# A change to a kernel

A Trainium2 kernel in Tile. Each change is traced through the code before it is run; then its result is given, and at the end why.

## The inputs

From the reference program:

~~~python
D_MODEL = 1024
BATCH = 1
SEQ = 1024
DEPTH = 2
DEC_BATCH = 8
DEC_SEQ = 4
PAST_LEN = 8192
PAGE_SIZE = 128
N_AB_LAYERS = (DEPTH + 1) // 2
N_C_LAYERS = DEPTH // 2
S5_WIDTH = D_MODEL // 2
S5_GROUP_CH = 16
S5_GROUPS = S5_WIDTH // S5_GROUP_CH
S5_STATE = 64
RET_HEADS = 4
RET_DK = (D_MODEL // 2) // RET_HEADS
RET_DV = RET_DK
RET_QK = RET_HEADS * RET_DK
RET_WIDTH = RET_HEADS * RET_DV
RET_CHUNK = 128
HG_EXPAND = 128
HG_HEADS = D_MODEL // HG_EXPAND
HG_DK = HG_EXPAND
HG_DV = D_MODEL // HG_HEADS
HG_QF = HG_HEADS * HG_DK
HG_WIDTH = HG_HEADS * HG_DV
HG_CHUNK = 16
D_FF = 2816
CONV_W = 3
AB_IN = S5_WIDTH + 2 * RET_QK + 2 * RET_WIDTH
C_IN = 2 * HG_QF + 2 * HG_WIDTH
NORM_EPS = 1e-6
ROPE_BASE = 10000.0
kernel_name = 'hybrid_s5_retention_hgrn2_convffn_step'
F32 = jnp.float32
~~~

The reference program's inputs, by name, type and shape:

~~~text
x_prompt: float32 [1, 1024, 1024]
x_sample: float32 [8, 4, 1024]
state_s5_re: float32 [1, 8, 32, 64]
state_s5_im: float32 [1, 8, 32, 64]
state_ret: float32 [1, 8, 4, 128, 128]
state_hgrn: float32 [1, 8, 8, 128, 128]
state_ffn_conv: float32 [2, 8, 2, 2816]
pos_sample: int32 [8]
norm_mix: float32 [2, 1024]
norm_ffn: float32 [2, 1024]
norm_final: float32 [1024]
w_in_ab: float32 [1, 1024, 2560]
s5_lam_re: float32 [1, 32, 64]
s5_lam_im: float32 [1, 32, 64]
s5_log_dt: float32 [1, 32]
s5_b_re: float32 [1, 32, 64, 16]
s5_b_im: float32 [1, 32, 64, 16]
s5_c_re: float32 [1, 32, 16, 64]
s5_c_im: float32 [1, 32, 16, 64]
s5_d: float32 [1, 32, 16]
s5_glu_w: float32 [1, 512, 512]
s5_glu_b: float32 [1, 512]
w_out_ab: float32 [1, 1024, 1024]
w_in_c: float32 [1, 1024, 4096]
hg_lb_logits: float32 [2, 1024]
hg_norm_w: float32 [1, 128]
w_out_c: float32 [1, 1024, 1024]
ffn_w_gate: float32 [2, 1024, 2816]
ffn_w_up: float32 [2, 1024, 2816]
ffn_conv_w: float32 [2, 3, 2816]
ffn_conv_b: float32 [2, 2816]
ffn_w_down: float32 [2, 2816, 1024]
~~~

## The kernel

This version passes the check below. Parts that the changes do not touch are left out, as marked.

~~~python
import math
from contextlib import ExitStack
import numpy as np
import concourse.bass as bass
import concourse.tile as tile
from concourse import mybir
from concourse._compat import with_exitstack
F32 = mybir.dt.float32
F32R = mybir.dt.float32r
I32 = mybir.dt.int32
U8 = mybir.dt.uint8
AF = mybir.ActivationFunctionType
OP = mybir.AluOpType
# ... lines 14 to 16 left out
SEQ = 1024
NB, TS = 8, 4
NS = NB * TS
NT = SEQ + NS
KD = D // 128
CH = ((0, 384), (384, 768), (768, NT))
DFF = 2816
NF = DFF // 128
GRP = 4
_CUTS = [0] + list(range(NF % GRP or GRP, NF + 1, GRP))
GROUPS = [list(range(a, b)) for a, b in zip(_CUTS, _CUTS[1:])]
RH, HH = 4, 8
SG, SH, SP, ST = 32, 16, 64, 8
NCK = SEQ // ST
EPS = 1e-6
# ... lines 32 to 42 stand in the diff
    for name, n in items:
        table[name] = (at, at + n)
        at += n
    return at
NVEC = _layout(VEC, [("nm0", 8), ("nm1", 8), ("nf0", 8), ("nf1", 8), ("nl", 8), ("glub", 4),
                     ("cw0", 3 * NF), ("cw1", 3 * NF), ("cb0", NF), ("cb1", NF), ("hgn", 1),
                     ("lb0", 8), ("lb1", 8), ("lre", SG), ("lim", SG), ("ldt", SG), ("d", SG)])
NCST = _layout(CST, [("decs", RH * NS), ("qdecs", RH * NS),
                     ("kdec", RH), ("kdecs", RH), ("inv", 1), ("sgn", 1), ("tpos", NS), ("bm", NB)])
# ... lines 52 to 59 left out
class Trunk:
    def __init__(self, ctx, tc, I, O):
        self.tc, self.nc, self.I, self.O = tc, tc.nc, I, O
# ... lines 63 to 65 left out
        self.wp = ctx.enter_context(tc.tile_pool(name="wp", bufs=2))
# ... lines 67 to 86 left out
        self.sacc = self.const.tile([128, NT], F32, name="sacc")
        self.rstd = self.const.tile([128, NT], F32, name="rstd")
    def nm(self, s):
        self.uid += 1
        return f"{s}_{self.uid}"
# ... lines 92 to 97 left out
    def row(self, s, dt=F32):
        return self.arena.tile([128, NT], dt, tag="row", name=self.nm(s))
    def acc(self):
        return self.psp.tile([128, 384], F32, tag="acc", name=self.nm("acc"), bufs=4)
    def misc(self, shape=(128, 512)):
        return self.psp.tile(list(shape), F32, tag="misc", name=self.nm("misc"), bufs=4)
    def tmp(self, s="t", dt=F32):
        return self.tp.tile([128, 384], dt, tag="tmp", name=self.nm(s))
    def recorded(self, fn):
        nc, ops = self.nc, []
        class Engine:
            def __init__(self, eng):
                self.eng = eng
            def __getattr__(self, name):
                return lambda *a, **k: ops.append(lambda: getattr(self.eng, name)(*a, **k))
# ... lines 113 to 118 left out
    def job(self, fn, ap=None, n=1024):
        self.jobs.append((fn, ap, n))
    def fetch(self, ap, n, rows=False):
        nc = self.nc
        if rows:
            hi, lo = self.row("whr", F32R), self.row("wlr", F32R)
        else:
            hi = self.wp.tile([128, 1024], F32R, tag="whi", name=self.nm("whi"))
            lo = self.wp.tile([128, 1024], F32R, tag="wlo", name=self.nm("wlo"))
        todo = []
        for c in range(0, n, 512):
            raw = self.wp.tile([128, 512], F32, tag="raw", name=self.nm("raw"))
            s = slice(c, c + 512)
            nc.sync.dma_start(raw, ap[:, s])
            def conv(raw=raw, s=s, eng=self.lo_eng):
                nc.scalar.activation(hi[:, s], raw, AF.Copy)
                eng.tensor_tensor(lo[:, s], raw, hi[:, s].bitcast(F32), OP.subtract)
            todo.append(conv)
        return (hi, lo), todo
    def at(self, dt, fn):
        self.seq += 1
        self.side.append(((self.now if self.base is None else self.base) + dt, self.seq, fn))
        self.side.sort(key=lambda x: x[:2])
# ... lines 142 to 144 left out
    def chain(self, t, steps):
        for dt, fn in steps:
            t += dt
            self.at(t, fn)
    def flush(self):
        self.run_side(None)
    def run_side(self, until):
        while self.side and (until is None or self.side[0][0] <= until):
# ... lines 153 to 155 left out
    def run_jobs(self):
# ... lines 157 to 166 left out
        def drain(todo):
            while todo:
                todo.pop(0)()
        self.begin, self.drain = begin, drain
        for i, (fn, ap, n) in enumerate(jobs):
# ... lines 172 to 174 left out
            while i not in got:
# ... lines 176 to 178 left out
            if nxt < len(wj) and not got:
                td = begin()
                for t in (0.7, 1.1):
                    self.at(t, lambda td=td: td and td.pop(0)())
            fn(w)
        self.jobs = []
    def mm1(self, ps, w, act, k, o, c0, c1, first, last):
        hi, lo = w
        ah, al = act[k]
        for p, (a, b) in enumerate(((hi, ah), (hi, al), (lo, ah))):
# ... lines 189 to 203 left out
    def split(self, src, c0, c1, pair, scale=None, defer=0.0):
        nc = self.nc
        hi, lo = pair
        h, l = hi[:, c0:c1], lo[:, c0:c1]
# ... lines 208 to 211 left out
        def rest():
            if scale is None:
                nc.vector.tensor_tensor(l, src, h.bitcast(F32), OP.subtract)
            else:
                nc.vector.scalar_tensor_tensor(l, src, scale, h.bitcast(F32), OP.mult, OP.subtract)
        self.later(defer, rest)
    def later(self, dt, fn):
        if dt:
            self.at(dt, fn)
        else:
            fn()
    def stat(self, k, src, c0, c1, eng, defer):
# ... lines 224 to 226 left out
        else:
            sq = self.tmp("sq")
            nc.scalar.activation(sq[:, :c1 - c0], src, AF.Square)
            self.later(defer, lambda: eng.tensor_tensor(self.sacc[:, c0:c1], self.sacc[:, c0:c1],
# ... lines 231 to 236 left out
    def rms1(self, ones, sq):
        nc = self.nc
        n = sq.shape[1]
# ... lines 240 to 245 left out
        return sq, self.tmp("rb")[:, :n], ps
# ... lines 247 to 255 left out
    def prep_chunk(self, k, src, c0, c1, hx, wname, eng=None):
        defer = 0.0 if eng else P["prep"]
# ... lines 258 to 261 left out
        self.stat(k, src, c0, c1, eng or self.nc.gpsimd, defer)
        if k == KD - 1 and eng is None:
            self.at(P["stats"], lambda: self.stats_done(c0, c1))
    def rnd(self, out, x, scale):
        nc = self.nc
        nc.vector.tensor_scalar(out, x, scale, MAGIC, OP.mult, OP.add)
        nc.vector.tensor_scalar(out, out, MAGIC, None, OP.subtract)
    def exp(self, out, x, n):
        nc = self.nc
        a, b, c, d = (self.tmp("ex")[:, :n] for i in range(4))
        ti = self.tmp("exi", I32)[:, :n]
        nc.vector.tensor_scalar(a, x, -87.0, 88.0, OP.max, OP.min)
        nc.vector.tensor_scalar(b, a, 1.0 / math.log(2.0), MAGIC, OP.mult, OP.add)
        nc.vector.tensor_scalar(c, b, MAGIC, None, OP.subtract)
# ... lines 276 to 282 left out
        nc.vector.tensor_scalar(ti, b.bitcast(I32), 23, None, OP.logical_shift_left)
        nc.vector.tensor_scalar(ti, ti, 127 << 23, None, OP.add)
        nc.vector.tensor_tensor(out, d, ti.bitcast(F32), OP.mult)
    def sincos(self, sin, cos, a, n):
        nc = self.nc
        k, kh, r, m = (self.tmp("sc")[:, :n] for i in range(4))
        two_pi = 2.0 * math.pi
# ... lines 290 to 293 left out
        nc.vector.tensor_tensor(k, k, kh, OP.subtract)
# ... lines 295 to 303 left out
        nc.vector.tensor_scalar(k, r, math.pi / 2, None, OP.add)
        nc.vector.tensor_scalar(m, k, math.pi, -two_pi, OP.is_gt, OP.mult)
# ... lines 306 to 310 left out
    def layer0(self):
        tc, nc, I, O = self.tc, self.nc, self.I, self.O
# ... lines 313 to 316 left out
        def start():
            self.lo_eng = nc.gpsimd
            self.tp = es.enter_context(tc.tile_pool(name="tpA", bufs=TPA))
            self.hp = es.enter_context(tc.tile_pool(name="hpA", bufs=2))
            self.s5 = es.enter_context(tc.tile_pool(name="s5p", bufs=1))
            self.cst = self.hp.tile([128, NCST], F32, name="cst", tag="cst", bufs=1)
            self.sample_setup()
        def first():
            W, xt = [], {}
            def x_in(*ks):
                for k in ks:
                    xt[k] = self.row("x0")
                    nc.sync.dma_start(xt[k], I["x"][k])
            def w_in(rt):
                hi, lo = (self.wp.tile([128, 1024], F32R, tag=t, name=self.nm(t)) for t in ("whi", "wlo"))
                W.append((hi, lo))
                for c in range(0, 1024, 512):
                    raw = self.wp.tile([128, 512], F32, tag="raw", name=self.nm("raw"))
                    nc.sync.dma_start(raw, I["w_ab"][rt][:, c:c + 512])
                    yield
                    nc.vector.tensor_copy(hi[:, c:c + 512], raw)
                    nc.gpsimd.tensor_tensor(lo[:, c:c + 512], raw, hi[:, c:c + 512].bitcast(F32), OP.subtract)
# ... lines 339 to 351 left out
            for k in range(KD):
# ... lines 353 to 363 left out
                for ci, (c0, c1) in enumerate(CH):
                    self.prep_chunk(k, xt[k][:, c0:c1], c0, c1, hx, "nm0", nc.vector if ci == 2 else nc.gpsimd)
                    play(P["set"])
# ... lines 367 to 375 left out
                c0, c1 = CH[ci]
                self.u_evac(us[t], None if i < 2 else p[:, :c1 - c0], c0, c1)
            for t in range(2):
                self.u_store(us[t], t)
            todo = self.begin()
# ... lines 381 to 406 stand in the diff
        for h in range(RH):
            R = {}
            def v_job(w, h=h, R=R):
                self.v_tile(w, hx, R)
                self.retention(h, R, yret, P["retL"] if h == RH - 1 else P["ret"])
            self.job(lambda w, R=R: self.rot_tile(w, hx, R, "q"), I["w_ab"][4 + h])
            self.job(lambda w, R=R: self.rot_tile(w, hx, R, "k"), I["w_ab"][8 + h])
            self.job(v_job, I["w_ab"][12 + h])
        es2 = ExitStack()
        gy, gs, ys, X, hn = {}, {}, {}, {}, {}
        def open2():
# ... lines 418 to 422 left out
            for h in range(RH):
                ys[4 + h] = tuple(self.pp.tile([128, NT], F32R, tag="p", name=self.nm("ys")) for _ in range(2))
                if h < RH - 1:
                    self.at(0.3 + 0.7 * h, lambda h=h: self.split(yret[h], 0, NT, ys[4 + h]))
        def open3():
# ... lines 428 to 430 left out
            for r in range(4):
                yl = self.pp.tile([128, NT], F32, tag="p", name=self.nm("yl"))
# ... lines 433 to 437 left out
                self.at(0.5 + 1.0 * r, lambda r=r, yl=yl: gelu(r, yl))
        def gelu(r, yl):
# ... lines 440 to 443 left out
            self.at(0.7, lambda: self.split(gy[r], 0, NT, gs[r]))
        for h in range(RH):
            if h == RH - 1:
                self.job(open2)
            self.job(lambda w, h=h: self.gate_tile(w, hx, yret[h], ys.get(4 + h)), I["w_ab"][16 + h])
        self.job(open3)
        def half(w, ks, mp, last):
# ... lines 451 to 457 left out
        def glu(w, mp):
            for i in range(2):
                m = 2 * mp + i
                ys[m] = tuple(self.pp.tile([128, NT], F32R, tag="p", name=self.nm("ys")) for _ in range(2))
                def evac(ci, ps, c0, c1, m=m):
                    t = self.tmp("sg")
# ... lines 464 to 468 left out
        for mp in range(4):
            self.job(lambda w, mp=mp: half(w, range(4, 8), mp, False), I["w_oab"][4 + mp])
        for mp in range(2):
            self.job(lambda w, mp=mp: glu(w, mp), I["w_glu"][mp])
        for mp in range(4):
            self.job(lambda w, mp=mp: half(w, range(4), mp, True), I["w_oab"][mp])
        self.job(lambda: es2.close())
# ... lines 476 to 499 left out
    def u_store(self, us, rt):
        nc = self.nc
        up = us[:, :SEQ].rearrange("p (j c) -> p j c", j=ST)
        d = self.uD[rt].rearrange("p (j c) -> p j c", c=136)
        sm = us[:, SEQ:].rearrange("p (t b) -> p t b", t=TS)
        for j0, o, os_ in ((0, 8, 0), (4, 0, 128)):
            nc.sync.dma_start(d[:, j0:j0 + 4, o:o + 128], up[:, j0:j0 + 4])
            nc.sync.dma_start(d[:, j0:j0 + 4, os_:os_ + NB], sm)
    def s5_setup(self):
        nc, sp = self.nc, self.s5
        n = SG
        def small(s):
            return sp.tile([128, n], F32, name=s, tag=s)
        dt, mag, ang, sn, cs = (small(s) for s in ("s_dt", "s_mag", "s_ang", "s_sn", "s_cs"))
# ... lines 514 to 517 left out
        self.exp(mag, dt, n)
        self.sincos(sn, cs, ang, n)
        self.ar = sp.tile([128, SG, 9], F32, name="ar")
        self.ai = sp.tile([128, SG, 9], F32, name="ai")
        ar, ai = self.ar, self.ai
        nc.vector.memset(ar[:, :, 0], 1.0)
# ... lines 524 to 543 stand in the diff
        ni = ai[:, :, 1]
        nc.vector.tensor_scalar(nr, ar[:, :, 1], 1.0, None, OP.subtract)
        nc.vector.tensor_tensor(den, lre, lre, OP.mult)
        nc.vector.tensor_tensor(t, lim, lim, OP.mult)
        nc.vector.tensor_tensor(den, den, t, OP.add)
        nc.vector.reciprocal(den, den)
        nc.vector.tensor_tensor(fr, nr, lre, OP.mult)
        nc.vector.tensor_tensor(t, ni, lim, OP.mult)
        nc.vector.tensor_tensor(fr, fr, t, OP.add)
        nc.vector.tensor_tensor(fr, fr, den, OP.mult)
        nc.vector.tensor_tensor(fi, ni, lre, OP.mult)
        nc.vector.tensor_tensor(t, nr, lim, OP.mult)
        nc.vector.tensor_tensor(fi, fi, t, OP.subtract)
# ... lines 557 to 572 stand in the diff
        nc.sync.dma_start(self.xs, self.I["st_s5"])
        self.zb = []
        for i in range(2):
            bz = sp.tile([128, 2, 144], F32, name=f"bz{i}")
            tz = sp.tile([128, 2, 128], F32, name=f"tz{i}")
            nc.gpsimd.memset(bz, 0.0)
            nc.gpsimd.memset(tz, 0.0)
            self.zb.append((bz, tz))
        nc.gpsimd.tensor_copy(self.sall[:, :, 0:8], self.xs)
    def u_load(self, u):
        nc = self.nc
        t = self.s5.tile([128, 4, 144], F32, tag="ush", name=self.nm("ush"), bufs=2)
# ... lines 585 to 591 left out
    def bc(self, u):
        t = self.s5.tile([128, 4, 4, SH], F32, tag="bc", name=self.nm("bc"), bufs=2)
        self.nc.sync.dma_start(t.rearrange("p a g h -> p (a g h)"), self.I["bc"][u])
        return t
    def bst(self, bc, g, n, out, f1, f2, swap):
        nc = self.nc
        x1, x2 = (1, 0) if swap else (0, 1)
        a = self.s5.tile([128, n, SH], F32, tag="ba", name=self.nm("ba"), bufs=2)
        b = self.s5.tile([128, n, SH], F32, tag="bb", name=self.nm("bb"), bufs=2)
        G = slice(g, g + n)
        l = slice(g % 4, g % 4 + n)
        nc.vector.tensor_tensor(a, bc[:, x1, l], f1[:, G, None].to_broadcast([128, n, SH]), OP.mult)
        nc.vector.tensor_tensor(b, bc[:, x2, l], f2[:, G, None].to_broadcast([128, n, SH]), OP.mult)
        if out.shape[2] == SH:
            nc.vector.tensor_tensor(out, a, b, OP.add)
        else:
            nc.vector.tensor_tensor(a, a, b, OP.add)
            nc.vector.tensor_copy(out.rearrange("p g (r h) -> p g r h", h=2 * SH)[:, :, :, 0:SH],
                                  a[:, :, None, :].to_broadcast([128, n, 4, SH]))
    def s5_x(self, u, t, dt):
        nc = self.nc
        ld = {}
        def pair(p):
            if p == 0:
                ld["bc"] = self.bc(u)
            bc = ld["bc"]
            g = 4 * u + 2 * p
            b1 = self.s5.tile([128, 2, SH], F32, tag="b1", name=self.nm("b1"), bufs=2)
            b2 = self.s5.tile([128, 2, SH], F32, tag="b2", name=self.nm("b2"), bufs=2)
            self.bst(bc, g, 2, b1, self.fr, self.fis, False)
            self.bst(bc, g, 2, b2, self.frs, self.nfi, True)
            va, vb = self.tmp("va"), self.tmp("vb")
            va4 = va[:, :256].rearrange("p (g j h) -> p g j h", g=2, h=SH)
            vb4 = vb[:, :256].rearrange("p (g j h) -> p g j h", g=2, h=SH)
            for i in range(2):
                sh = [128, ST, SH]
                nc.gpsimd.tensor_tensor(va4[:, i], b1[:, i, None, :].to_broadcast(sh),
                                        self.ar[:, g + i, 7::-1][:, :, None].to_broadcast(sh), OP.mult)
                nc.gpsimd.tensor_tensor(vb4[:, i], b2[:, i, None, :].to_broadcast(sh),
                                        self.ai[:, g + i, 7::-1][:, :, None].to_broadcast(sh), OP.mult)
            nc.gpsimd.tensor_tensor(va[:, :256], va[:, :256], vb[:, :256], OP.add)
            self.at(P["x1"], lambda: turn(p, va))
        def turn(p, va):
            if p == 0:
                ld["ut"] = self.u_load(u)
            pt = self.misc()
            vt = self.tmp("vt")
            for i in range(2):
                nc.tensor.transpose(pt[:, 128 * i:128 * i + 128], va[:, 128 * i:128 * i + 128], self.ident)
            nc.scalar.activation(vt[:, :256], pt[:, :256], AF.Copy)
            self.at(P["x2"], lambda: prod(p, vt))
        def prod(p, vt):
            G = slice(4 * u + 2 * p, 4 * u + 2 * p + 2)
            ut = ld["ut"]
            px = self.misc()
            for i in range(2):
                nc.tensor.matmul(px[:, 136 * i:136 * i + 136], vt[:, 128 * i:128 * i + 128],
                                 ut[:, 2 * p + i, 8:144], start=True, stop=True)
            pv = px[:, :272].rearrange("p (g c) -> p g c", g=2)
            nc.scalar.activation(self.sall[:, G, 9:137], pv[:, :, 0:128], AF.Copy)
# ... lines 652 to 686 stand in the diff
        def pair(p):
            if p == 0:
                ld["bc"] = self.bc(u)
# ... lines 690 to 695 stand in the diff
                nc.gpsimd.tensor_scalar(bc[:, 3], bc[:, 3], -1.0, None, OP.mult)
            ca, cb = self.tmp("ca"), self.tmp("cb")
            ca3 = ca[:, :320].rearrange("p (g c) -> p g c", g=2)
            nc.gpsimd.memset(ca3[:, :, 0:16], 0.0)
            cb3 = cb[:, :288].rearrange("p (g c) -> p g c", g=2)
            for i in range(2):
                sh = [128, 9, SH]
# ... lines 703 to 705 left out
                nc.gpsimd.tensor_tensor(oa, bc[:, 2, gi, None, :].to_broadcast(sh),
                                        self.ar[:, g + i, :, None].to_broadcast(sh), OP.mult)
                nc.gpsimd.tensor_tensor(ob, bc[:, 3, gi, None, :].to_broadcast(sh),
                                        self.ai[:, g + i, :, None].to_broadcast(sh), OP.mult)
            nc.gpsimd.tensor_tensor(ca3[:, :, 16:160], ca3[:, :, 16:160], cb3, OP.add)
            self.at(P["y1"], lambda: toep(p, bz3, t3, ca3))
        def toep(p, bz3, t3, ca3):
# ... lines 713 to 720 left out
            for q in range(4):
                s = slice(32 * q, 32 * q + 32)
                nc.scalar.activation(t3[s, :, 32 * q:128], p3[s, :, 0:128 - 32 * q], AF.Copy)
            self.at(P["y2"], lambda: prod(p, ca3, t3))
        def prod(p, ca3, t3):
            g = 4 * u + 2 * p
            if p == 0:
                ld["yt"] = sp.tile([128, 4, 136], F32, tag="ysh", name=self.nm("ysh"), bufs=1)
            ut, yt = ld["ut"], ld["yt"]
            py = self.misc()
            for i in range(2):
                o = 136 * i
                nc.tensor.matmul(py[:, o:o + 136], ca3[:, i, 32:160], self.sall[:, g + i, 0:136],
                                 start=True, stop=False)
                nc.tensor.matmul(py[:, o:o + 136], t3[:, i], ut[:, 2 * p + i, 0:136], start=False, stop=True)
            for i in range(2):
                nc.vector.scalar_tensor_tensor(yt[:, 2 * p + i], ut[:, 2 * p + i, 0:136], self.v("d", g + i),
                                               py[:, 136 * i:136 * i + 136], OP.mult, OP.add)
            if p == 1:
                dst = self.yD[u // 2][64 * (u % 2):64 * (u % 2) + 64].rearrange("(g h) c -> h g c", h=SH)
                for j in range(ST):
# ... lines 742 to 755 stand in the diff
        nc.vector.tensor_scalar(self.st[:, SEQ:], self.st[:, SEQ:], self.c("sgn"), None, OP.mult)
        nc.vector.tensor_tensor(self.ct, self.ct, self.rstd, OP.mult)
        nc.vector.tensor_tensor(self.st, self.st, self.rstd, OP.mult)
    def rot_tile(self, w, hx, R, name):
        nc = self.nc
        dst = self.row("qr")
        R[name] = dst
        def evac(ci, ps, c0, c1):
            n = c1 - c0
            t = self.tmp("rt")
# ... lines 766 to 770 left out
    def v_tile(self, w, hx, R):
        nc = self.nc
        vt = self.hp.tile([128, 8, 128], F32, tag="vt", name=self.nm("vt"))
        vs = self.hp.tile([NS, 128], F32, tag="vs", name=self.nm("vs"))
        R["v"], R["vs"] = vt, vs
        def evac(ci, ps, c0, c1):
            n = c1 - c0
            t = self.tmp("vf")
            nc.vector.tensor_tensor(t[:, :n], ps, self.rstd[:, c0:c1], OP.mult)
            self.at(P["vt"], lambda: tok(t, c0, c1))
        def tok(t, c0, c1):
# ... lines 782 to 785 left out
            if c1 > SEQ:
                nc.tensor.transpose(pt[0:NS, 128 * nb:128 * nb + 128], t[:, 128 * nb:128 * nb + NS], self.ident)
                nc.scalar.activation(vs, pt[0:NS, 128 * nb:128 * nb + 128], AF.Copy)
# ... lines 789 to 791 left out
    def sample_load(self, st_in):
        out = []
        for hf in range(2):
            S = self.hp.tile([128, 4, 128], F32, tag="half", name=self.nm("sst"))
# ... lines 796 to 798 left out
    def sample_setup(self):
        self.vm = self.hp.tile([64, 4, 128], F32, tag="vm", name=self.nm("vm"), bufs=1)
        self.nc.gpsimd.memset(self.vm[32:64], 0.0)
        self.ksb = []
        for i in range(2):
            ks = self.hp.tile([64, 128], F32, tag=f"ks{i}", name=self.nm("ks"), bufs=1)
# ... lines 805 to 807 left out
    def sample_k(self, ks_ps, kscale):
        ks = self.ksb[self.nks % 2]
        self.nks += 1
        self.nc.scalar.activation(ks[0:NS], ks_ps, AF.Copy, scale=kscale)
        return ks
    def sample_vm(self, vs, hf):
        sh = [NS, 4, 128]
        self.nc.gpsimd.tensor_tensor(self.vm[0:NS], vs[:, None, :].to_broadcast(sh),
                                     self.bmask[0:NS, 4 * hf:4 * hf + 4, None].to_broadcast(sh), OP.mult)
    def sample_kv(self, S, hf, ks, decay, out, qs, po):
        nc = self.nc
        for b in range(4):
            bb = 4 * hf + b
            nc.tensor.matmul(po[:, 4 * bb:4 * bb + 4], S[:, b], qs[:, 4 * bb:4 * bb + 4],
                             start=False, stop=(bb == NB - 1), skip_group_check=True)
# ... lines 823 to 830 left out
                nc.vector.scalar_tensor_tensor(S[:, b], S[:, b], decay[:, bb:bb + 1],
                                               pk[:, 128 * b:128 * b + 128], OP.mult, OP.add)
        nc.sync.dma_start(out[:, 4 * hf:4 * hf + 4], S)
    def retention(self, h, R, yret, span):
        nc = self.nc
        o = yret[h] = self.row("yr")
# ... lines 837 to 843 stand in the diff
        R["S"] = None
        st = {}
        def first(n):
            c = slice(128 * n, 128 * n + 128)
            ps = self.misc()
            nc.tensor.matmul(ps[:, 0:128], k[:, c], q[:, c], start=True, stop=True)
            nc.tensor.transpose(ps[:, 128:256], k[:, c], self.ident)
            sT = self.hp.tile([128, 128], F32, tag="sT", name=self.nm("sT"), bufs=3)
            kt = self.hp.tile([128, 128], F32, tag="kt", name=self.nm("kt"), bufs=3)
# ... lines 853 to 855 left out
            if n:
                qd = self.hp.tile([128, 128], F32, tag="qd", name=self.nm("qd"), bufs=3)
                nc.gpsimd.tensor_tensor(qd, q[:, c], qdec, OP.mult)
            st[n] = sT, kt, qd
        def second(n):
# ... lines 861 to 867 left out
            S2 = self.hp.tile([128, 128], F32, tag="S", name=self.nm("S"))
# ... lines 869 to 874 left out
            if n == SEQ // 128 - 1:
                nc.sync.dma_start(self.O["ret"][h][:, 0], S2)
        def sample0():
            st["ld"] = self.sample_load(self.I["st_ret"][h])
        def sample1():
            ps = self.misc()
            nc.tensor.matmul(ps[0:NS, 0:NS], k[:, sc], q[:, sc], start=True, stop=True)
            nc.tensor.transpose(ps[0:NS, 128:256], k[:, sc], self.ident)
            sT = self.hp.tile([128, 128], F32, tag="sT", name=self.nm("sT"), bufs=3)
            qd = self.hp.tile([128, 128], F32, tag="qd", name=self.nm("qd"), bufs=3)
            nc.vector.tensor_tensor(sT[0:NS, 0:NS], ps[0:NS, 0:NS],
                                    self.c("decs")[0:NS, NS * h:NS * h + NS], OP.mult)
            nc.gpsimd.tensor_tensor(qd[:, 0:NS], q[:, sc], self.c("qdecs")[:, NS * h:NS * h + NS], OP.mult)
            st["s"] = sT, qd, self.sample_k(ps[0:NS, 128:256], self.c("kdecs", h)[0:NS])
            self.sample_vm(vs, 0)
        def sample2():
            sT, qd, ks = st["s"]
            st["po"] = self.misc()
            nc.tensor.matmul(st["po"][:, 0:NS], vs, sT[0:NS, 0:NS], start=True, stop=False, skip_group_check=True)
            sample3(0)
            self.sample_vm(vs, 1)
        def sample3(hf):
            sT, qd, ks = st["s"]
            self.sample_kv(st["ld"][hf], hf, ks, float(gam ** TS), self.O["ret"][h][:, 1:9], qd, st["po"])
            if hf:
                nc.scalar.activation(o[:, sc], st["po"][:, 0:NS], AF.Copy)
        u = span / 10.0
        lag = 1.0 if h == RH - 1 else P["lagA"]
        for n in range(SEQ // 128):
            self.at(1.4 + u * n, lambda n=n: first(n))
            self.at(1.4 + u * n + lag, lambda n=n: second(n))
        t = 1.4 + 4.5 * u
        self.chain(t, [(0.0, sample0), (0.0, sample1), (lag, sample2), (P["kv"], lambda: sample3(1))])
        self.at(max(1.4 + 7 * u + lag, t + lag + P["kv"]) + 0.1, lambda: self.head_norm(
            o, None, *((nc.vector, 0.7) if h == RH - 1 else (nc.gpsimd,))))
    def head_norm(self, o, wcol, eng, f=1.0):
        nc = self.nc
        def squares():
            st["f"] = []
            for c0, c1 in CH:
                sq = self.tmp("nsq")[:, :c1 - c0]
# ... lines 916 to 922 left out
        def newton():
            for r in st["r"]:
                self.rms3(*r)
                eng.tensor_tensor(r[0], r[0], r[1], OP.mult)
        def scale():
            for (c0, c1), (a, b, ps) in zip(CH, st["r"]):
                oc = o[:, c0:c1]
                if wcol is None:
                    eng.tensor_tensor(oc, oc, a, OP.mult)
# ... lines 932 to 934 left out
        self.chain(0.0, [(0.0, squares), (f * P["n1"], means), (f * P["n2"], est), (f * P["n3"], newton),
                         (f * P["n4"], scale)])
    def gate_tile(self, w, hx, y, pair=None):
        nc = self.nc
        def evac(ci, ps, c0, c1):
            n = c1 - c0
            t = self.tmp("gt")
# ... lines 942 to 947 left out
    def ffn(self, l, X, hx, wname, X_dst):
        tc, nc, I, O = self.tc, self.nc, self.I, self.O
# ... lines 950 to 952 left out
        def start():
            self.tp = es.enter_context(tc.tile_pool(name=f"tpF{l}", bufs=10, reuse_waits="tile"))
            self.fp = es.enter_context(tc.tile_pool(name=f"fpF{l}", bufs=10, reuse_waits="tile"))
            self.stc = self.fp.tile([128, NF, NB, 2], F32, name=self.nm("stc"), tag="stc", bufs=1)
            self.cvo = self.fp.tile([128, NF, 18], F32, name=self.nm("cvo"), tag="cvo", bufs=1)
            nc.sync.dma_start(self.stc, I["st_conv"][l])
        self.job(start)
# ... lines 960 to 962 left out
        def gate(w, m):
            prev = [None]
            def evac(ci, ps, c0, c1):
# ... lines 966 to 975 left out
                if last:
                    e = ext[:, 2 + npr:2 + npr + 6 * NB].rearrange("p (b s) -> p b s", s=6)
# ... lines 978 to 980 left out
                    nc.gpsimd.tensor_copy(self.cvo[:, m, 0:2], ext[:, npr:npr + 2])
                    nc.gpsimd.tensor_copy(self.cvo[:, m, 2:18].rearrange("p (b s) -> p b s", s=2), e[:, :, 4:6])
                    ln = npr + 6 * NB
                prev[0] = ext
                cv = self.tmp("cv")
# ... lines 986 to 992 left out
                s = self.tmp("sl")
                nc.gpsimd.tensor_tensor(s[:, :npr], cv[:, :npr], self.rstd[:, c0:c0 + npr], OP.mult)
                if last:
                    nc.gpsimd.tensor_tensor(
                        s[:, npr:n].rearrange("p (b t) -> p b t", t=TS),
                        cv[:, 2 + npr:2 + npr + 6 * NB].rearrange("p (b s) -> p b s", s=6)[:, :, 0:4],
# ... lines 999 to 1001 left out
        def up(w, m):
            hh = self.fp.tile([128, NT], F32R, tag="hid", name=self.nm("hdh"))
            hl = self.fp.tile([128, NT], F32R, tag="hid", name=self.nm("hdl"))
# ... lines 1005 to 1011 left out
        def down(w, gi, mp):
# ... lines 1013 to 1015 left out
            for i in range(per):
                m = per * mp + i
                def evac(ci, ps, c0, c1, m=m):
                    nc.vector.tensor_tensor(X[m][:, c0:c1], ps, X[m][:, c0:c1], OP.add)
                    if fin:
                        self.prep_chunk(m, X[m][:, c0:c1], c0, c1, hn, wname)
                        if X_dst is not None and c1 == NT:
                            nc.sync.dma_start(X_dst[m], X[m])
                self.dense(w, H, evac, ks=grp, off=128 * len(grp) * i)
        def emit_down(gi):
            for mp in range(KD * len(GROUPS[gi]) // 8):
                self.job(lambda w, gi=gi, mp=mp: down(w, gi, mp),
                         I["w_dn"][l][gi][mp])
        def down_out(w):
# ... lines 1030 to 1032 left out
            def more():
                if len(W) < len(aps):
                    w, todo = self.fetch(aps[len(W)], 1024, rows=True)
                    W.append(w)
                    self.at(0.35 if len(W) == 2 else 0.8, lambda: (self.drain(todo), more()))
            more()
            T = {}
            for ci, (c0, c1) in enumerate(CH):
                n = c1 - c0
                for m in range(KD):
# ... lines 1043 to 1045 left out
                    self.mm(ps, W[m // per], H, grp, 128 * len(grp) * (m % per), c0, c1)
                    x = X[m][:, c0:c1]
                    nc.vector.tensor_tensor(x, ps[:, :n], x, OP.add)
                    self.stat(m, x, c0, c1, nc.vector if c1 == NT else nc.gpsimd, 0.0)
                    if m not in T:
                        T[m] = self.row("fy")
# ... lines 1052 to 1058 stand in the diff
                self.at(P["fin"], lambda c0=c0, c1=c1: self.stats_done(c0, c1))
                for m in range(KD):
                    self.at(P["fin"] + 0.5 + 0.25 * m, lambda m=m, out=out: out(m))
        for gi, grp in enumerate(GROUPS):
            for i, m in enumerate(grp):
                self.job(lambda w, m=m: gate(w, m), I["w_gate"][l][m])
# ... lines 1065 to 1077 stand in the diff
    def layer1(self, hx, xD):
        tc, nc, I, O = self.tc, self.nc, self.I, self.O
        es = ExitStack()
        Y = {}
        def start():
            self.lo_eng = nc.gpsimd
            self.tp = es.enter_context(tc.tile_pool(name="tpC", bufs=TPC, reuse_waits="tile"))
            self.hp = es.enter_context(tc.tile_pool(name="hpC", bufs=2, reuse_waits="tile"))
            hp = self.hp
            self.mdiag = hp.tile([128, 128], U8, tag="mdiag", name="mdiag", bufs=1)
            self.msamp = hp.tile([NS, NS], U8, tag="msamp", name="msamp", bufs=1)
            for t, n, src in ((self.mdiag, 128, I["mdiag"]), (self.msamp, NS, I["msamp"])):
                mt = self.tmp("mask")
                nc.sync.dma_start(mt[0:n, :n], src)
                nc.vector.tensor_copy(t, mt[0:n, :n])
            bm = hp.tile([128, NB], F32, tag="bmC", name="bmC", bufs=1)
            nc.sync.dma_start(bm, I["cst"][:, CST["bm"][0]:CST["bm"][1]])
            self.bmask = bm
            self.endA = hp.tile([128, 384], F32, tag="endA", name="endA", bufs=1)
            self.endB = hp.tile([128, 288], F32, tag="endB", name="endB", bufs=1)
            self.d1 = []
            for i in range(2):
                t = hp.tile([128, 384], F32, tag=f"d1{i}", name=f"d1{i}", bufs=1)
# ... lines 1101 to 1103 left out
            for i in range(2):
                t = hp.tile([128, 388], F32, tag=f"f0{i}", name=f"f0{i}", bufs=1)
# ... lines 1106 to 1113 left out
            for i in range(3):
                t = hp.tile([128, 128], F32, tag=f"sTb{i}", name=f"sTb{i}", bufs=1)
                nc.gpsimd.memset(t, 0.0)
                self.sTb.append(t)
            self.sTs = hp.tile([NS, NS], F32, tag="sTs", name="sTs", bufs=1)
# ... lines 1119 to 1122 left out
        self.job(start)
        def qtile(w, R):
            q = self.hp.tile([128, NT], F32, tag="kr", name=self.nm("hq"))
# ... lines 1126 to 1129 left out
        def ftile(w, R, h):
            R["z"] = {}
            def evac(ci, ps, c0, c1):
                z = self.tmp("hz")
# ... lines 1134 to 1138 left out
            self.hgrn(h, R, Y[h], P["hgL"] if h == HH - 1 else 9.0 if h < LAG else 12.0)
        es2 = ExitStack()
        X, hn, ys = {}, {}, {}
        def open2():
# ... lines 1143 to 1147 left out
            for h in range(HH):
                ys[h] = tuple(self.pp.tile([128, NT], F32R, tag="p", name=self.nm("ys")) for _ in range(2))
                if h < HH - 1:
                    self.at(0.2 + 0.4 * h, lambda h=h: self.split(Y[h], 0, NT, ys[h]))
        def gjob(h):
            self.job(lambda w, h=h: self.gate_tile(w, hx, Y[h], ys.get(h)), I["w_c"][24 + h])
        for h in range(HH):
            R = {}
            self.job(lambda w, R=R: qtile(w, R), I["w_c"][h])
            self.job(lambda w, R=R, h=h: ftile(w, R, h), I["w_c"][8 + h])
            self.job(lambda w, R=R: self.v_tile(w, hx, R), I["w_c"][16 + h])
            if h >= LAG:
                gjob(h - LAG)
        for h in range(HH - LAG, HH):
            if h == HH - 1:
                self.job(open2)
            gjob(h)
        for m in range(KD):
            self.job(lambda w, m=m: self.out_tile(w, ys, m, xD[m], X, hn, "nf1"),
                     I["w_oc"][m])
        self.job(lambda: es2.close())
        return X, hn
    def hg_lb(self):
        nc, hp = self.nc, self.hp
        a, b = self.v("lb0"), self.v("lb1")
        t = [hp.tile([128, 8], F32, tag=f"lbt{i}", name=f"lbt{i}", bufs=1) for i in range(4)]
        m, e0, e1, s = t
        nc.vector.tensor_tensor(m, a, b, OP.max)
        nc.vector.tensor_tensor(e0, a, m, OP.subtract)
        nc.vector.tensor_tensor(e1, b, m, OP.subtract)
# ... lines 1178 to 1183 left out
        self.lb = hp.tile([128, 8], F32, tag="lb", name="lb", bufs=1)
        self.oml = hp.tile([128, 8], F32, tag="oml", name="oml", bufs=1)
        nc.vector.tensor_tensor(s, e0, e1, OP.add)
        nc.vector.tensor_tensor(self.lb, s, e0, OP.subtract)
        nc.vector.tensor_scalar(self.oml, self.lb, -1.0, 1.0, OP.mult, OP.add)
        self.nom = hp.tile([128, 8], F32, tag="nom", name="nom", bufs=1)
        nc.vector.tensor_scalar(self.nom, self.oml, -1.0, None, OP.mult)
    def hgrn(self, h, R, o, span):
        nc, hp = self.nc, self.hp
        V, G = nc.vector, nc.gpsimd
# ... lines 1194 to 1199 left out
        def prep(ci):
# ... lines 1201 to 1212 left out
            self.chain(0.0, [(P["c1"], lambda: scans(ci, n, last)), (P["c2"], lambda: base(ci, n, np_, c0, c1)),
                             (P["c3"], lambda: levels(ci, n, np_, c0, c1)), (P["c4"], lambda: kfin(ci, n))])
        def scans(ci, n, last):
# ... lines 1216 to 1219 left out
            F, S = d["F"], d["S"] = self.tmp("hF"), self.tmp("hS")
            V.tensor_tensor_scan(F[:, :n], f0[:, :n], d1[:, :n], 0.0, OP.mult, OP.add)
            V.tensor_tensor_scan(S[:, n - 1::-1], f0[:, n:0:-1], end[:, n - 1::-1], 0.0, OP.mult, OP.add)
        def base(ci, n, np_, c0, c1):
            d = C[ci]
            k, F, S, q = d["k"], d["F"], d["S"], R["q"][:, c0:c1]
            Rc, qm, km = self.tmp("hR"), self.tmp("qm"), self.tmp("km")
# ... lines 1227 to 1230 left out
            G.tensor_tensor(qmo, qo, Fo, OP.mult)
            G.tensor_tensor(kme, ke, Se, OP.mult)
# ... lines 1233 to 1236 left out
            if n > np_:
                s = slice(np_, n)
# ... lines 1239 to 1364 left out
def _consts():
# ... lines 1366 to 1375 left out
    dq = np.stack([dec, qdec], 2).astype(np.float32)
# ... lines 1377 to 1396 left out
def _arrays(a):
    A = dict(_consts())
# ... lines 1399 to 1422 left out
    s5 = np.stack([a["state_s5_re"][0], a["state_s5_im"][0]])
# ... lines 1424 to 1447 left out
def _split_outs(r):
    y = r["y"].reshape(D, NT).T
    s5p = r["s5p"].reshape(2, SP, SG).transpose(0, 2, 1)
    s5s = r["s5s"].reshape(2, SP, SG, NB).transpose(0, 3, 2, 1)
    ret = r["ret"].transpose(2, 0, 1, 3)
# ... lines 1453 to 1460 left out
def kernel(**inputs):
# ... lines 1462 to 1464 left out
    arrays, I, O = {}, {}, {}
    for name, a in _arrays({k: np.asarray(v) for k, v in inputs.items()}).items():
        arrays[f"in_{name}_dram"] = a
        I[name] = nc.dram_tensor(f"in_{name}_dram", a.shape, mybir.dt.from_np(a.dtype), kind="ExternalInput").ap()
    for name, shape in _OUTS.items():
        O[name] = nc.dram_tensor(f"out_{name}_dram", shape, F32, kind="ExternalOutput").ap()
# ... lines 1471 to 1482 left out
~~~

## The check

Each version is built for the chip and then run in the instruction-level simulator with its race detector on. The run must end, and the outputs must be finite and agree with the reference within bounds. A version can fail by a data race, a semaphore race, a deadlock, NaN or inf, wrong values, a read of memory that it has not written, or a refusal by the build. The simulator fills memory that was never written with NaN and refuses most reads of bytes that still belong to an earlier tile. Tile gives a tile its slot at its first write; tiles of one tag take their slots in the order in which the code first writes them, while other ready work may be reordered; a deadlock over slots is found when the kernel is built. The race detector takes semaphore waits and drains, with what follows from them, as order. Queue order serves between TensorE's matmuls and transposes, except in the row-tile case below; on another engine it does not order a compute instruction's write after an earlier compute instruction's read, whatever the distance. It also counts as data races, when nothing orders them, two engines on one PSUM bank and 32-partition quadrant, reads included; two matmuls from different row tiles of one tiling mode into one bank and quadrant; and two Pool instructions in which different Q7 cores both read or both write the same 16 partitions, the cores being counted from each operand's start partition. A wait on an engine's compute instruction covers its earlier compute instructions. Most reads of SBUF or PSUM bytes last written under another tensor's name are refused, padding included.

## Change 1, to the kernel above

~~~diff
--- before.py
+++ after.py
@@ -32,11 +32,11 @@
 MAGIC = 12582912.0
 VEC = {}
 CST = {}
-TPA, TPC, LAG = 11, 24, 5
+TPA, TPC, LAG = 10, 24, 5
 P = {"stats": 1.5, "prep": 0.6, "fin": 0.8, "n1": 1.3, "n2": 0.6, "n3": 0.5, "n4": 0.6,
      "vt": 1.2, "lagA": 1.4, "lagC": 1.4, "kv": 1.3,
      "x1": 1.6, "x2": 1.4, "y1": 1.5, "y2": 1.5,
-     "x0": 1.2, "x": 1.0, "set": 3, "scan0": 6.0, "scan": 20.0, "y": 1.7, "ret": 9.0, "retL": 5.0, "hgL": 8.0,
+     "x0": 0.3, "x": 1.0, "set": 4, "y": 3.5, "ret": 9.0, "retL": 5.0, "hgL": 8.0,
      "c1": 0.6, "c2": 0.5, "c3": 0.6, "c4": 0.5, "t0": 3.4}
 def _layout(table, items):
     at = 0
@@ -381,26 +381,33 @@
             for t in (0.7, 1.1):
                 self.at(t, lambda: todo and todo.pop(0)())
             play(len(setup))
-            self.at(0.1, self.rot_tables)
+            self.rot_load()
+            self.at(2.0, self.rot_tables)
             u_work(0)
             u_work(1)
             self.u_tile(w2, hx, us[2], range(3))
             self.u_store(us[2], 2)
             u_work(2)
         def u_work(rt):
+            t = P["x0"] + P["x"] * 2 * rt - 3.0 * max(rt - 1, 0)
             for i in range(2):
-                self.s5_x(2 * rt + i, P["x0"] + P["x"] * (2 * rt + i) - 3.0 * max(rt - 1, 0), 0.5 * P["x"])
+                self.s5_x(2 * rt + i, t + P["x"] * i, 0.5 * P["x"])
+            t += 1.5 * P["x"] + P["x1"] + P["x2"] + 0.3
+            for j in range(1, 8):
+                self.at(t + 0.28 * j, lambda j=j: self.s5_within(8 * rt, 8, j))
+            if rt < 3:
+                return
+            t += 2.3
+            self.at(t, self.s5_samples)
+            for b in range(1, 16):
+                self.at(t + 0.15 * b, lambda b=b: self.s5_carry(b))
+            for u in range(8):
+                self.s5_y(u, t + 2.5 + P["y"] * u, 0.5 * P["y"])
         def u_job(w, rt):
             us = self.row("us")
             self.u_tile(w, hx, us, range(len(CH)))
             self.u_store(us, rt)
             u_work(rt)
-            if rt == 3:
-                t, n = P["scan0"], P["scan"]
-                for c in range(0, NCK, 2):
-                    self.at(t + n * c / NCK, lambda c=c: self.s5_scan(c, c + 2))
-                for u in range(8):
-                    self.s5_y(u, t + n - 0.5 + P["y"] * u, 0.5 * P["y"])
         self.job(start)
         self.job(first)
         self.job(lambda w: u_job(w, 3), I["w_ab"][3])
@@ -524,20 +531,29 @@
         nc.vector.memset(ai[:, :, 0], 0.0)
         nc.vector.tensor_tensor(ar[:, :, 1], mag, cs, OP.mult)
         nc.vector.tensor_tensor(ai[:, :, 1], mag, sn, OP.mult)
+        self.mr = sp.tile([128, SG, 8], F32, name="mr")
+        self.ms = sp.tile([128, SG, 8], F32, name="ms")
+        mr, mi = self.mr, self.ms
         ta, tb = (self.tmp("pw")[:, :4 * SG].rearrange("p (g t) -> p g t", t=4) for i in range(2))
-        k = 1
-        while k < 8:
-            xr, xi = ar[:, :, 1:k + 1], ai[:, :, 1:k + 1]
-            yr = ar[:, :, k:k + 1].to_broadcast([128, SG, k])
-            yi = ai[:, :, k:k + 1].to_broadcast([128, SG, k])
-            a, b = ta[:, :, :k], tb[:, :, :k]
-            nc.vector.tensor_tensor(a, xr, yr, OP.mult)
-            nc.vector.tensor_tensor(b, xi, yi, OP.mult)
-            nc.vector.tensor_tensor(ar[:, :, k + 1:2 * k + 1], a, b, OP.subtract)
-            nc.vector.tensor_tensor(a, xr, yi, OP.mult)
-            nc.vector.tensor_tensor(b, xi, yr, OP.mult)
-            nc.vector.tensor_tensor(ai[:, :, k + 1:2 * k + 1], a, b, OP.add)
-            k *= 2
+        def powers(pr, pi, o):
+            k = 1
+            while k < 8:
+                xr, xi = pr[:, :, o:o + k], pi[:, :, o:o + k]
+                yr = pr[:, :, o + k - 1:o + k].to_broadcast([128, SG, k])
+                yi = pi[:, :, o + k - 1:o + k].to_broadcast([128, SG, k])
+                a, b = ta[:, :, :k], tb[:, :, :k]
+                d = slice(o + k, o + 2 * k)
+                nc.vector.tensor_tensor(a, xr, yr, OP.mult)
+                nc.vector.tensor_tensor(b, xi, yi, OP.mult)
+                nc.vector.tensor_tensor(pr[:, :, d], a, b, OP.subtract)
+                nc.vector.tensor_tensor(a, xr, yi, OP.mult)
+                nc.vector.tensor_tensor(b, xi, yr, OP.mult)
+                nc.vector.tensor_tensor(pi[:, :, d], a, b, OP.add)
+                k *= 2
+        powers(ar, ai, 1)
+        nc.vector.tensor_copy(mr[:, :, 0:1], ar[:, :, 8:9])
+        nc.vector.tensor_copy(mi[:, :, 0:1], ai[:, :, 8:9])
+        powers(mr, mi, 0)
         fr = small("s_fr")
         fi = small("s_fi")
         den, nr, t = mag, sn, cs
@@ -557,16 +573,16 @@
         nc.vector.tensor_tensor(fi, fi, den, OP.mult)
         self.fr = fr
         self.fis, self.frs, self.nfi = small("s_fis"), small("s_frs"), small("s_nfi")
-        self.nai = small("s_nai")
-        self.nai4 = small("s_nai4")
+        self.si4 = small("s_si4")
         lo, hi = slice(0, 64), slice(64, 128)
         nc.vector.tensor_scalar(self.nfi, fi, -1.0, None, OP.mult)
         nc.vector.tensor_copy(self.fis[lo], self.nfi[lo])
         nc.vector.tensor_copy(self.fis[hi], fi[hi])
         nc.vector.tensor_scalar(self.frs[lo], fr[lo], -1.0, None, OP.mult)
         nc.vector.tensor_copy(self.frs[hi], fr[hi])
-        nc.vector.tensor_scalar(self.nai, ai[:, :, 8], -1.0, None, OP.mult)
-        nc.vector.tensor_scalar(self.nai4, ai[:, :, 4], -1.0, None, OP.mult)
+        nc.vector.tensor_copy(self.si4[lo], ai[lo, :, 4])
+        nc.vector.tensor_scalar(self.si4[hi], ai[hi, :, 4], -1.0, None, OP.mult)
+        nc.vector.tensor_scalar(self.ms[hi], mi[hi], -1.0, None, OP.mult)
         self.sall = sp.tile([128, SG, 137], F32, name="sall")
         self.xs = sp.tile([128, SG, NB], F32, name="s_xs")
         nc.gpsimd.memset(self.sall[:, :, 8:9], 0.0)
@@ -652,35 +668,52 @@
             nc.vector.tensor_copy(self.xs[:, G, :], pv[:, :, 128:136])
         for p in range(2):
             self.at(t + p * dt, lambda p=p: pair(p))
-    def s5_scan(self, c0, c1):
-        nc, sp = self.nc, self.s5
+    def s5_mac(self, eng, d, s, mr, ms, shape, tmp):
         lo, hi = slice(0, 64), slice(64, 128)
-        A, B, N = self.ar[:, :, 8], self.ai[:, :, 8], self.nai
-        if c0 == 0:
-            ar, ai, na = self.ar[:, :, 4:5], self.ai[:, :, 4:5], self.nai4[:, :, None]
-            s = self.sall[:, :, 0:8]
-            t2 = self.tmp("s_t2")[:, :SG * NB].rearrange("p (g b) -> p g b", b=NB)
-            sh = [64, SG, NB]
-            nc.vector.tensor_tensor(t2[hi], s[lo], ai[lo].to_broadcast(sh), OP.mult)
-            nc.vector.tensor_tensor(t2[lo], s[hi], na[hi].to_broadcast(sh), OP.mult)
-            nc.vector.tensor_tensor(self.xs, self.xs, t2, OP.add)
-            nc.vector.tensor_tensor(t2, s, ar.to_broadcast([128, SG, NB]), OP.mult)
-            nc.vector.tensor_tensor(self.xs, self.xs, t2, OP.add)
-            nc.sync.dma_start(self.O["s5s"], self.xs)
-        for c in range(c0, c1):
-            s = self.sall[:, :, 8 + c]
-            x = self.sall[:, :, 9 + c]
-            t1 = sp.tile([128, SG], F32, tag="sc_t1", name=self.nm("t1"), bufs=2)
-            t2 = sp.tile([128, SG], F32, tag="sc_t2", name=self.nm("t2"), bufs=2)
-            nc.vector.tensor_tensor(t2[hi], s[lo], B[lo], OP.mult)
-            nc.vector.tensor_tensor(t2[lo], s[hi], N[hi], OP.mult)
-            nc.vector.tensor_tensor(t1, s, A, OP.mult)
-            nc.vector.tensor_tensor(x, x, t2, OP.add)
-            nc.vector.tensor_tensor(x, x, t1, OP.add)
-        if c1 == NCK:
-            f = sp.tile([128, SG], F32, name="s_fin")
-            nc.gpsimd.tensor_copy(f, self.sall[:, :, 136])
-            nc.sync.dma_start(self.O["s5p"], f)
+        t1, t2 = tmp
+        half = [64] + shape[1:]
+        eng.tensor_tensor(t2[hi], s[lo], ms[lo].to_broadcast(half), OP.mult)
+        eng.tensor_tensor(t2[lo], s[hi], ms[hi].to_broadcast(half), OP.mult)
+        eng.tensor_tensor(t1, s, mr.to_broadcast(shape), OP.mult)
+        eng.tensor_tensor(d, d, t2, OP.add)
+        eng.tensor_tensor(d, d, t1, OP.add)
+    def s5_blocks(self, g, n):
+        return self.sall[:, g:g + n, 9:137].rearrange("p g (b j) -> p g b j", j=8)
+    def s5_samples(self):
+        sh = [128, SG, NB]
+        t = [self.tmp("s_t")[:, :SG * NB].rearrange("p (g b) -> p g b", b=NB) for i in range(2)]
+        self.s5_mac(self.nc.vector, self.xs, self.sall[:, :, 0:8], self.ar[:, :, 4:5], self.si4[:, :, None], sh, t)
+        self.nc.sync.dma_start(self.O["s5s"], self.xs)
+    def s5_within(self, g, n, j):
+        x = self.s5_blocks(g, n)
+        sh = [128, n, 16]
+        t = [self.tmp("s_t")[:, :16 * n].rearrange("p (g b) -> p g b", b=16) for i in range(2)]
+        G = slice(g, g + n)
+        self.s5_mac(self.nc.vector, x[:, :, :, j], x[:, :, :, j - 1], self.mr[:, G, 0:1], self.ms[:, G, 0:1], sh, t)
+    def s5_carry(self, b):
+        x = self.s5_blocks(0, SG)
+        t = [self.tmp("s_t")[:, :SG] for i in range(2)]
+        self.s5_mac(self.nc.vector, x[:, :, b, 7], x[:, :, b - 1, 7], self.mr[:, :, 7], self.ms[:, :, 7], [128, SG], t)
+        if b == 15:
+            f = self.s5.tile([128, SG], F32, name="s_fin", tag="s_fis")
+            self.nc.gpsimd.tensor_copy(f, self.sall[:, :, 136])
+            self.nc.sync.dma_start(self.O["s5p"], f)
+    def s5_spread(self, g, n):
+        x = self.s5_blocks(g, n)
+        t = [self.tmp("s_t")[:, :105 * n].rearrange("p (g b j) -> p g b j", b=15, j=7) for i in range(2)]
+        G = slice(g, g + n)
+        sh = [128, n, 15, 7]
+        lo, hi = slice(0, 64), slice(64, 128)
+        t1, t2 = t
+        half = [64] + sh[1:]
+        eng = self.nc.gpsimd
+        s, d = x[:, :, 0:15, 7:8], x[:, :, 1:16, 0:7]
+        mr, ms = self.mr[:, G, None, 0:7], self.ms[:, G, None, 0:7]
+        eng.tensor_tensor(t2[hi], s[lo].to_broadcast(half), ms[lo].to_broadcast(half), OP.mult)
+        eng.tensor_tensor(t2[lo], s[hi].to_broadcast(half), ms[hi].to_broadcast(half), OP.mult)
+        eng.tensor_tensor(t1, s.to_broadcast(sh), mr.to_broadcast(sh), OP.mult)
+        eng.tensor_tensor(d, d, t2, OP.add)
+        eng.tensor_tensor(d, d, t1, OP.add)
     def s5_y(self, u, t, dt):
         nc, sp = self.nc, self.s5
         ld = {}
@@ -690,6 +723,7 @@
             bc = ld["bc"]
             g = 4 * u + 2 * p
             bz3, t3 = self.zb[p]
+            self.s5_spread(g, 2)
             self.bst(bc, g, 2, bz3[:, :, 16:144], self.fr, self.fis, False)
             if p == 0:
                 nc.gpsimd.tensor_scalar(bc[:, 2], bc[:, 2], self.c("sgn"), -1.0, OP.mult, OP.mult)
@@ -742,14 +776,17 @@
                     nc.sync.dma_start(dst[:, :, 136 * j:136 * j + 136], yt[16 * j:16 * j + 16])
         for p in range(2):
             self.at(t + p * dt, lambda p=p: pair(p))
-    def rot_tables(self):
+    def rot_load(self):
         nc = self.nc
         self.ct, self.st = self.row("ct"), self.sacc
         nc.sync.dma_start(self.ct[:, :SEQ], self.I["rot"][0])
         nc.sync.dma_start(self.st[:, :SEQ], self.I["rot"][1])
-        pi, pf = self.tmp("pos_i", I32)[:, :NS], self.tmp("pos_f")[:, :NS]
-        nc.sync.dma_start(pi, self.I["pos"])
-        nc.vector.tensor_copy(pf, pi)
+        self.pos = self.tmp("pos_i", I32)[:, :NS]
+        nc.sync.dma_start(self.pos, self.I["pos"])
+    def rot_tables(self):
+        nc = self.nc
+        pf = self.tmp("pos_f")[:, :NS]
+        nc.vector.tensor_copy(pf, self.pos)
         nc.vector.tensor_tensor(pf, pf, self.c("tpos"), OP.add)
         nc.vector.tensor_scalar(pf, pf, self.c("inv"), None, OP.mult)
         self.sincos(self.st[:, SEQ:], self.ct[:, SEQ:], pf, NS)
@@ -837,7 +874,7 @@
         q, k, vt, vs = R["q"], R["k"], R["v"], R["vs"]
         self.bmask = self.c("bm")
         gam = 1.0 - 2.0 ** (-5.0 - h)
-        dq = self.hp.tile([128, 2, 128], F32, tag="dq", name=self.nm("dq"))
+        dq = self.hp.tile([128, 2, 128], F32, tag="dq", name=self.nm("dq"), bufs=1)
         nc.sync.dma_start(dq, self.I["dq"][h])
         dec, qdec = dq[:, 0], dq[:, 1]
         sc = slice(SEQ, NT)
@@ -1052,7 +1089,7 @@
                     nc.scalar.activation(T[m][:, c0:c1], x, AF.Copy, scale=self.v("nl", m))
                     self.tick(len(grp) / (2 * KD))
                 def out(m, c0=c0, c1=c1):
-                    eng = nc.gpsimd if c1 == NT and m % 3 == 2 else nc.vector
+                    eng = nc.vector if c1 == NT and m % 3 != 2 else nc.gpsimd
                     t = T[m][:, c0:c1]
                     eng.tensor_tensor(t, t, self.rstd[:, c0:c1], OP.mult)
                     (nc.scalar if c1 == NT and m % 2 else nc.sync).dma_start(O["y"][m][:, c0:c1], t)
@@ -1065,13 +1102,13 @@
                 self.job(lambda w, m=m: up(w, m), I["w_up"][l][m])
                 if i == 0 and gi:
                     emit_down(gi - 1)
+        self.job(lambda: self.at(1.5, lambda: nc.sync.dma_start(O["conv"][l], self.cvo.rearrange("p m c -> p (m c)"))))
         if wname is None:
             self.job(down_out, I["w_dn"][l][-1][0])
         else:
             emit_down(len(GROUPS) - 1)
         def end():
             self.flush()
-            nc.sync.dma_start(O["conv"][l], self.cvo.rearrange("p m c -> p (m c)"))
             es.close()
         self.job(end)
         return hn
~~~

### Trace

1. The diff in order.
 - Constants: `TPA` 11 to 10, so tag "tmp" has 10 slots in layer 0. `x0`, `set` and `y` change; `scan0` and `scan` go.
 - `first`/`u_work`/`u_job`: `rot_load` runs at once and `rot_tables` at 2.0. The scan becomes `s5_within`, `s5_samples`, `s5_carry` and `s5_y`.
 - `s5_setup`: new tiles `mr`, `ms` [128,32,8] and helper `powers`. `si4` replaces `nai4`, and `nai` goes.
 - `s5_scan` becomes `s5_mac`, `s5_blocks`, `s5_samples`, `s5_within`, `s5_carry`, `s5_spread`. `s_fin` takes tag "s_fis". `s5_y` calls `s5_spread` on Pool.
 - `rot_tables` is split in two. `dq` gets bufs=1. `out` swaps engines. The job for the `O["conv"]` DMA moves ahead of the last down projection.

2. Powers. `powers(ar, ai, 1)` with k=1 reads [1:2] and [1:2] and writes [2:3]. With k=2 it reads [1:3] and [2:3] and writes [3:5]; with k=4 it writes [5:9]. That matches the old loop. `powers(mr, mi, 0)` starts from ar[8] and writes [1:2], [2:4], [4:8], so m[i] = A^(8(i+1)). Scratch width 4 is enough. `ms[hi]` is negated only after the powers. The old form used `B[lo]` and `-ai[hi]`; the new one uses `ms[lo]` = +mi and `ms[hi]` = -mi. The signs agree, and `si4` does the same at power 4.

3. Recurrence. Column 8 of `sall` is zero and 9:137 is 16 blocks of 8. Within: x[b,j] += m[0]*x[b,j-1] for j=1..7. Carry: x[b,7] += m[7]*x[b-1,7] for b=1..15. Spread: x[b,0:7] += m[0:7]*x[b-1,7]. Block 0 is complete already. Block 1, j=0 gets A^8 of the end of block 0; block 15, j=6 gets m[6]. This equals the serial scan. Are the values wrong? Not by this arithmetic.

4. Times. For rt=0 the pairs run at 0.3, 0.8, 1.3, 1.8 and `prod` follows 3.0 later, ending at 4.8. Within starts at 0.3+1.5+1.6+1.4+0.3+0.28 = 5.38, after it. For rt=3, t is 0.3+6-6 = 0.3, within ends at 5.1+1.96 = 7.06, samples come at 7.4, carry ends at 7.4+2.25 = 9.65, and `s5_y` starts at 9.9. Emission order is producer before consumer. The last `s5_y` pair is near 9.9+24.5+1.75 = 36.15, with its `prod` 3.0 later. The hgrn spans (9.0 for three jobs, 12.0 for four) suggest about 3 units a job, so `open2` and `open3` come near 45 and 48. Nothing printed contradicts that.

5. Shapes. Within: [128,8,16] against `mr[:, G, 0:1]` broadcast, 128 scratch columns. Samples: 256 columns. Spread: 105*2 = 210 of 384 columns. Its operands have three free dims (2, 15, 7), starting at partitions 0 or 64 in SBUF. In each half-width product both inputs start in the same quadrant, so the VectorE hang named by the Trainium skill (VectorE: DVE Perf Modes) does not arise in `s5_mac`.

6. Tag "tmp" with 10 slots. At `rot_tables` (2.0), roughly three `va`, one `vt`, `pos`, `pf` and four `sc` tiles are live: ten. A `va` is freed by its transposes, which need a misc slot. No cycle is visible.

7. `s_fin` on tag "s_fis", bufs=1. `self.fis` is still read by `self.bst(bc, g, 2, bz3[:, :, 16:144], self.fr, self.fis, False)` in all 16 pairs of `s5_y`, emitted after carry b=15. Is that a slot deadlock? The copy into `s_fin` has to wait for those reads. They need `bc`, `ba`, `bb` and `bz3`, not `s_fin`. If later work may be reordered past the copy, the copy can simply fall behind.
 A cycle would close if a spread had to wait for the copy's read of column 136. Spread writes columns 17..135, skipping each j=7, so the bytes are disjoint. A tracker that takes bounding ranges would join them: then spread(u) waits for the copy, `prod`(u) for spread(u), `toep`(u+1) for `prod`(u) through `t3`, and bst(u+2) for `toep`(u+1) through `bz3`, while the copy waits for bst(u+2). That rests on unseen behaviour, so it stays a possible D.

8. `s5_spread` on Pool, first pair g=0. In order:
 (a) `t2[hi] = s[lo] * ms[lo]`: 64 partitions. Counted from each operand's start, cores 0-3 read 0..63 and write 64..127.
 (b) `t2[lo] = s[hi] * ms[hi]`: cores 0-3 read partitions 64..127 of `sall` and write t2 0..63.
 (c) `t1 = s * mr`: 128 partitions, so cores 4-7 read partitions 64..127 of `sall`.
 (d), (e): the adds into `d`, full width.
 Do (b) and (c) meet the rule on different Q7 cores? Both read x[64:128, g:g+2, 0:15, 7], the same bytes. Core 0 reads 64..79 in (b) and core 4 reads them in (c).

9. Does anything order (b) and (c)? (c) writes `t1` and reads `s` and `mr`; (b) writes `t2` and reads `s` and `ms`. (c) writes `t1` and reads `s` and `mr`, (b) writes `t2` and reads `s` and `ms`, so no RAW, WAR or WAW joins them. A slot wait of (c) on t1 concerns an older "tmp" tile, whose accessors precede this spread, so it does not cover (b). The Trainium skill (GPSIMD Engine Reference) states that consecutive Pool instructions are no barrier between the cores. The suspicion stays open and meets the check's clause on two Pool instructions whose different cores both read one group of 16 partitions.

10. The other Pool pairs in spread: (a) and (c) read `s[lo]` with the same cores 0-3. (d) reads t2 64..127 with cores 4-7 after cores 0-3 wrote them in (a); that is a RAW and gets a wait. The old cross-half work was on `nc.vector` only, so this core mismatch is new. It recurs in all 16 pairs.

11. Remaining hunks.
 - `dq` bufs=1: `first(7)` falls at 1.4+0.9*7 = 7.7, and the next head's first at about 9+1.4. There is no interleaving in tag "dq", so no cycle.
 - `rot_load`: `st` is `sacc`, now written 0.1 earlier; the lines that finish its statistics are left out. `pos` is written by DMA before `rot_tables` reads it.
 - `O["conv"]`: emitted after the last gate and `up` jobs; `cvo` is written in the gate evacuations, and `end` flushes before the pool closes.
 - `out`: GpSimd reads SBUF rows only.
 - Space: `mr` and `ms` add 2 KiB; one tmp slot (1.5 KiB) and one `dq` (1 KiB) go.

12. Weighing. The arithmetic, times and shapes hold. Two places stay open. The build-time slot cycle through "s_fis" is taken to need a coarse overlap test, and on that reading without it reordering resolves the wait. The Pool reads of steps 8 and 9 are unordered on every schedule that the printed lines allow, and the check names that case. The forecast is a data race in `s5_spread`, between the product into `t2[lo]` and the product into `t1`.

Verdict before the run: it fails with a data race (chance of passing: 30 in 100).

### Result

The version deadlocked.

~~~text
DeadlockException: Deadlock detected!
Tile s_fin_2107 (needed by I-2108, InstTensorCopy from kernel.py::699) is waiting for a slot of tag 's_fis' of pool 's5p' (bufs=1); all of that tag's slots are held by s_fis_166.
If the tiles on a line above must be live at the same time, raise bufs= for their tag or give some of them another tag.
  line 1516, in kernel: with tile.TileContext(nc) as tc:
~~~

## Trying a fix

Step 7: `s_fin_2107` needs the only "s_fis" slot, held by `s_fis_166`, which the 16 later `bst(..., self.fis, False)` calls still read; the copy I-2108 waits for them. Its cycle likely closes through `s5_spread`. `s_fin` needs a slot free of later readers: its own tag.

~~~diff
--- before.py
+++ after.py
@@ -696,5 +696,5 @@
         self.s5_mac(self.nc.vector, x[:, :, b, 7], x[:, :, b - 1, 7], self.mr[:, :, 7], self.ms[:, :, 7], [128, SG], t)
         if b == 15:
-            f = self.s5.tile([128, SG], F32, name="s_fin", tag="s_fis")
+            f = self.s5.tile([128, SG], F32, name="s_fin", tag="s_fin")
             self.nc.gpsimd.tensor_copy(f, self.sall[:, :, 136])
             self.nc.sync.dma_start(self.O["s5p"], f)
~~~

With its own slot, `s_fin` waits only for the last carry, so the cycle is gone. The tag adds 128 bytes per partition; the change freed more than that in layer 0, so space should hold. The hidden risk is the pair of steps 8 and 9: in `s5_spread` Pool cores 0-3 and 4-7 read partitions 64 to 127 of `sall`, and the trace found no order between them. That makes a data race slightly likelier than a pass. Chance of passing: 42 in 100.

The patched version passed the check.

The pass confirms that the slot was the fault; the edge through `s5_spread` stays unproven, and the patched version was not run on a chip. The patch cures the fault for the check, adds no order, keeps the rest of the change and gives up only 128 bytes per partition. The forecast's "slightly likelier than a pass" was wrong: no race was reported. No other printed place clearly shows the same slip; for `dq`, now at bufs=1, that rests on the estimated times of step 11.

## Why change 1 failed

A tile gets its slot at its first write, and with one slot in the tag that write waits for every read of the tile before it. Here the reads come behind the write in code order, so they must never need anything that waits for it. `self.fis` is still in use at carry 15. Before the change `s_fin` had no `tag=` argument and took its default tag, so its copy waited for no read of `self.fis`.

On a chip. The build stops while the instructions are being ordered, so no program exists and nothing reaches a chip.

The trace in hindsight. Step 7 reached the right tag, both sides of the wait and a plausible chain, then demoted it: "the copy can simply fall behind". It did name a wait of `s5_spread` on the copy, but set it aside as "unseen behaviour"; step 12 repeated this with "without it reordering resolves the wait". A sole slot claimed while 16 pairs still read its tenant should have ranked first, all the more as a slot deadlock stops the build before any race can be detected.

Step 8 counts the cores and partitions correctly, but step 12 was too sure of what follows. The patched version keeps the same `s5_spread` lines and passes, so "unordered on every schedule" does not stand as a forecast for this check. Either something orders the `t2[lo]` and `t1` products or the detector does not count them; the check's clause on Pool cores speaks for the first, but the printed lines do not settle it. If nothing orders them, the hazard would stay on a chip, and the patch does not touch it. Step 10 missed a like pair: (a) writes partitions 64 to 127 of `t2` with cores 0-3, and (c) writes the same partitions of `t1` with cores 4-7. The times in step 4 recount correctly.

To carry over. When a change gives a late tile the tag of an earlier one at bufs=1, list every read of the earlier tile emitted after the new tile's first write. If any such read needs, directly or through other work, something that waits for that write, the slots deadlock. One link to suspect is work that writes the bytes which the new write reads; another, where an engine's order is fixed, is work that comes after the new write on its engine.
